# A change to a kernel

A Trainium2 kernel in Tile for eight cores. Each change is traced through the code before it is run; then its result is given, and at the end why.

## The inputs

From the reference program:

~~~python
D_MODEL = 1024
BATCH = 1
SEQ = 256
DEPTH = 2
D_CONV = D_MODEL
CONV_GROUPS = 8
SHORT_CONV_K = 3
D_RNN = D_MODEL
RNN_HEADS = 4
RNN_HEAD_DIM = D_RNN // RNN_HEADS
RNN_CONV_K = 4
LRU_C = 8.0
N_BRANCH = 2
D_FF = 2816
D_IN = 3 * D_CONV + 2 * D_RNN + N_BRANCH * D_MODEL
SPLITS = (D_CONV, 2 * D_CONV, 3 * D_CONV, 3 * D_CONV + D_RNN, 3 * D_CONV + 2 * D_RNN)
ALPHA = (2.0 * DEPTH) ** 0.25
BETA = (8.0 * DEPTH) ** -0.25
LN_EPS = 1e-5
kernel_name = "hybrid_shortconv_rglru_macaron_deepnorm"
_drawn_inputs = setup_float32
def setup_float32(seed: int = 0) -> dict:
    key = jax.random.key(0)
    ks = jax.random.split(key, 20)
    f32 = jnp.float32
    nrm = lambda k, shape, scale: jax.random.normal(k, shape, f32) * scale
    x = jax.random.normal(ks[0], (BATCH, SEQ, D_MODEL), f32)
    w_in = nrm(ks[1], (DEPTH, D_MODEL, D_IN), D_MODEL ** -0.5)
    b_merge = nrm(ks[2], (DEPTH, N_BRANCH * D_MODEL), 0.1)
    sc_w = nrm(ks[3], (DEPTH, SHORT_CONV_K, D_CONV), SHORT_CONV_K ** -0.5)
    rc_w = nrm(ks[4], (DEPTH, RNN_CONV_K, D_RNN), RNN_CONV_K ** -0.5)
    rc_b = nrm(ks[5], (DEPTH, D_RNN), 0.02)
    rg_w = nrm(ks[6], (DEPTH, 2, RNN_HEADS, RNN_HEAD_DIM, RNN_HEAD_DIM), RNN_HEAD_DIM ** -0.5)
    rg_b = nrm(ks[7], (DEPTH, 2, D_RNN), 0.1)
    u = jax.random.uniform(ks[8], (DEPTH, D_RNN), f32, 0.9, 0.999)
    s_a = u ** (1.0 / LRU_C)
    a_param = jnp.log(s_a) - jnp.log1p(-s_a)
    w_out_conv = nrm(ks[9], (DEPTH, D_CONV, D_MODEL), D_CONV ** -0.5)
    w_out_rnn = nrm(ks[10], (DEPTH, D_RNN, D_MODEL), D_RNN ** -0.5)
    w_o = nrm(ks[11], (DEPTH, D_MODEL, D_MODEL), BETA * D_MODEL ** -0.5)
    ffn_w1 = nrm(ks[12], (DEPTH, 2, D_MODEL, 2 * D_FF), D_MODEL ** -0.5)
    ffn_w2 = nrm(ks[13], (DEPTH, 2, D_FF, D_MODEL), BETA * D_FF ** -0.5)
    ln_g = 1.0 + nrm(ks[14], (DEPTH, 3, D_MODEL), 0.02)
    ln_b = nrm(ks[15], (DEPTH, 3, D_MODEL), 0.02)
    return {"x": x, "w_in": w_in, "b_merge": b_merge, "sc_w": sc_w, "rc_w": rc_w,
            "rc_b": rc_b, "rg_w": rg_w, "rg_b": rg_b, "a_param": a_param,
            "w_out_conv": w_out_conv, "w_out_rnn": w_out_rnn, "w_o": w_o,
            "ffn_w1": ffn_w1, "ffn_w2": ffn_w2, "ln_g": ln_g, "ln_b": ln_b}
def setup_float32(seed=0):
    import zlib
    import numpy as np
    out = dict(_drawn_inputs(seed))
    spreads = {}
    factors = {'b_merge': 5.035, 'rc_b': 3.927, 'rg_b': 8.0}
    for name, (base, spread) in spreads.items():
        noise = np.random.default_rng([zlib.crc32(name.encode()), seed]).standard_normal(out[name].shape)
        drawn = base * np.exp(spread * noise) if base else spread * noise
        out[name] = __import__('jax').numpy.asarray(drawn.astype(out[name].dtype))
    for name, factor in factors.items():
        out[name] = (out[name] * factor).astype(out[name].dtype)
    return out
def setup_inputs():
    return {k: jnp.asarray(v).astype(jnp.bfloat16) for k, v in setup_float32(0).items()}
~~~

## The kernel

This version passes the check below.

~~~python
from concourse import mybir, bass
from concourse.masks import make_identity
BF = mybir.dt.bfloat16
F32 = mybir.dt.float32
I32 = mybir.dt.int32
ALU = mybir.AluOpType
AF = mybir.ActivationFunctionType
ALL = ("core_a", "core_b", "hbm")
PAIR = ("core_a", "core_b")
G8 = [list(range(8))]
D = 1024
DFF = 2816
FS = DFF // 8
ALPHA = 4.0 ** 0.25
EPS = 1e-5
ALPHA_HI = 1.4140625
MAGIC = float(0x5F3759DF)
C0, C1, C2 = 1.87661283, -1.25212918, 0.37551654
MM = 62
LV = 127
LEAD = 1700
class Mark:
    def __init__(self, eng, fl):
        self.eng, self.fl = eng, fl
    def __getattr__(self, name):
        f = getattr(self.eng, name)
        def call(*a, **k):
            i = f(*a, **k)
            if self.fl.on:
                self.fl.marks.append((self.fl.end, i))
            return i
        return call
class Flow:
    def __init__(self):
        self.free = {}
        self.procs = []
        self.ev = {}
        self.n = 0
        self.cur = None
        self.fill = None
        self.on = False
        self.end = 0.0
        self.marks = []
        self.resv = {}
    def spawn(self, gen, vt=0.0, prio=0, h=None):
        self.n += 1
        p = [vt, prio, self.n, gen, None, h if h is not None else (self.cur[5] if self.cur else 0)]
        self.procs.append(p)
        c = self.cur
        self._advance(p)
        self.cur = c
    def _advance(self, p):
        self.cur = p
        try:
            p[4] = next(p[3])
        except StopIteration:
            self.procs.remove(p)
    def fire(self, name, delay=0.0):
        self.ev[name] = self.cur[0] + delay
    def run(self):
        while self.procs:
            best = None
            for p in self.procs:
                r = p[4]
                if r[0] == "wait":
                    if r[1] not in self.ev:
                        continue
                    start = max(p[0], self.ev[r[1]])
                else:
                    start = max(p[0], self.free.get(r[0], 0.0))
                    if r[0] == "DMA" and len(r) > 3:
                        for t in sorted(self.resv.values()):
                            if start + r[1] > t and start < t + 700:
                                start = t + 730
                key = (start, p[1], p[0], p[2])
                if best is None or key < best[0]:
                    best = (key, start, p)
            assert best is not None, [p[4] for p in self.procs]
            _, start, p = best
            r = p[4]
            if r[0] == "wait":
                p[0] = start
            else:
                eng, dur = r[0], r[1]
                self.start = start
                if eng == "PE" and self.fill:
                    self.fill(self.free.get("PE", 0.0), start, dur)
                self.free[eng] = self.end = start + dur
                p[0] = start + (r[2] if len(r) > 2 else dur + 200)
            self._advance(p)
def input_shard_spec():
    return {
        "sc_w": (None, None, ALL),
        "rc_w": (None, None, PAIR),
        "rc_b": (None, PAIR),
        "rg_w": (None, None, PAIR, None, "hbm"),
        "rg_b": (None, None, ALL),
        "a_param": (None, ALL),
        "w_out_conv": (None, None, ALL),
        "w_out_rnn": (None, None, ALL),
        "w_o": (None, ALL, None),
        "ffn_w2": (None, None, ALL, None),
    }
def kernel(tc, ins, outs):
    nc = tc.nc
    out = outs[0]
    pid = nc.sync.partition_id()
    vpid = nc.vector.partition_id()
    gpid = nc.gpsimd.partition_id()
    fl = Flow()
    V, S, P, T = Mark(nc.vector, fl), Mark(nc.scalar, fl), nc.gpsimd, Mark(nc.tensor, fl)
    Sync = mybir.DependencyInfo(mybir.DependencyClass.Sync, mybir.DependencyReason.DATA)
    E = mybir.EngineType
    with tc.sbuf_pool(name="w", bufs=1) as wp, tc.sbuf_pool(name="act", bufs=2) as ap, tc.psum_pool(
        name="ps", bufs=7
    ) as pp, tc.psum_pool(name="warm", bufs=1) as warmp, tc.manual_schedule(engines={E.PE, E.Activation, E.DVE, E.Pool, E.SP}):
        def bank(shape, dt=F32):
            return pp.tile(shape, dt, name="ps", tag="ps")
        wz = wp.tile([128, 512], BF, name="wz")
        V.memset(wz[:], 0.0)
        wps = warmp.tile([128, 512], F32, name="wps")
        cols = []
        def keep_warm(free, start, dur):
            t = free
            while t + 260 < start - 500:
                if sum(n for at, n in cols if at > t - 3400) < 3600:
                    nc.tensor.matmul(wps[:], wz[:, 0:128], wz[:], start=True, stop=True)
                    cols.append((t, 512))
                t += 260
            cols.append((start + dur / 2, dur / MM * 128))
        mm = T.matmul
        xtok = [ap.tile([128, D], BF, name=f"xtok{h}", tag="asrc", bufs=3) for h in (0, 1)]
        xin = ins["x"][0].rearrange("(h p) f -> p h f", p=128)
        nc.sync.dma_start(out=xtok[0][:], in_=xin[:, 0])
        apar = wp.tile([2, 128], BF, name="apar")
        nc.scalar.dma_start(out=apar[:], in_=ins["a_param"][:, :])
        nc.scalar.dma_start(out=xtok[1][:], in_=xin[:, 1])
        ident = wp.tile([128, 128], BF, name="ident")
        make_identity(nc, ident[:])
        ones = wp.tile([128, 128], BF, name="ones")
        V.memset(ones[:], 1.0 / D)
        al = wp.tile([128, 2, 128], BF, name="al")
        ahi = ALPHA_HI
        V.tensor_scalar(al[:, 0], ident[:], ahi, None, ALU.mult)
        V.tensor_scalar(al[:, 1], ident[:], ALPHA - ahi, None, ALU.mult)
        prm1 = wp.tile([96, 128], BF, name="prm1")
        prm2 = wp.tile([36, 128], BF, name="prm2")
        P.memset(prm2[:], 0.0)
        nc.gpsimd.dma_start(out=prm1[0:48], in_=ins["ln_g"].rearrange("l i (t p) -> (l i t) p", p=128))
        nc.gpsimd.dma_start(out=prm1[48:96], in_=ins["ln_b"].rearrange("l i (t p) -> (l i t) p", p=128))
        nc.gpsimd.dma_start(out=prm2[0:16], in_=ins["rc_w"].rearrange("l i (t p) -> (l i t) p", p=128))
        nc.gpsimd.dma_start(out=prm2[16:20], in_=ins["rc_b"].rearrange("l (t p) -> (l t) p", p=128))
        nc.gpsimd.dma_start(out=prm2[20:26], in_=ins["sc_w"].rearrange("l i p -> (l i) p"))
        nc.gpsimd.dma_start(out=prm2[28:32], in_=ins["rg_b"].rearrange("l g p -> (l g) p"))
        nc.gpsimd.dma_start(
            out=prm2[32:36],
            in_=ins["b_merge"].rearrange("l (g c) -> (l g) c", g=2)[:, bass.ds(gpid * 128, 128)],
        )
        W1, W2, WIN, RG, WOC, WOR, WO = {}, {}, {}, {}, {}, {}, {}
        for l in (0, 1):
            for s in (0, 1):
                W1[l, s] = wp.tile([128, 2, 8, FS], BF, name=f"w1_{l}{s}")
                W2[l, s] = wp.tile([128, 3, D], BF, name=f"w2_{l}{s}")
                V.memset(W2[l, s][0:32, 2, :], 0.0)
        def load(dur, name, dst, src):
            yield "DMA", dur, dur, 1
            i = nc.sync.dma_start(out=dst, in_=src)
            best = None
            for m in reversed(fl.marks):
                if fl.start > 9000 and m[0] <= fl.start - LEAD and (best is None or m[0] > best[0]):
                    best = m
            if best is not None:
                tc.add_manual_dep(i.ins, best[1].ins.name, Sync, reason="pace")
            if name is not None:
                fl.fire(name, 2000)
        def load_ffn(l, s):
            src = ins["ffn_w1"][l, s].rearrange("(k p) c -> p k c", p=128)
            for gu in (0, 1):
                for k in (0, 4):
                    yield from load(
                        1100,
                        ("w1", l, s, gu) if k else None,
                        W1[l, s][:, gu, k : k + 4, :],
                        src[:, k : k + 4, bass.ds(pid * FS + gu * DFF, FS)],
                    )
            src2 = ins["ffn_w2"][l, s]
            yield from load(
                1590, None, W2[l, s][:, 0:2, :], src2[0:256].rearrange("(k p) c -> p k c", p=128)
            )
            yield from load(600, ("w2", l, s), W2[l, s][32:128, 2, :], src2[256:352])
        def load_mix(l):
            src = ins["w_in"][l].rearrange("(k p) c -> p k c", p=128)
            seg = {}
            WIN[l] = seg
            xr = wp.tile([128, 8, 256], BF, name=f"wxr{l}")
            seg["xe"], seg["xo"] = xr[:, :, 0:128], xr[:, :, 128:256]
            for k in (0, 4):
                yield from load(
                    800,
                    ("xe", l) if k else None,
                    xr[:, k : k + 4, :],
                    src[:, k : k + 4, bass.ds((pid // 2) * 256 + 3 * D, 256)],
                )
            fl.fire(("xo", l), 2000)
            RG[l] = wp.tile([128, 2, 2, 128], BF, name=f"rg{l}")
            for g in (0, 1):
                yield from load(
                    370, ("rg", l) if g else None, RG[l][:, g], ins["rg_w"][l, g, 0].rearrange("(k p) c -> p k c", p=128)
                )
            for n, o in (("c", D), ("v", 2 * D), ("b", 0), ("y", 4 * D), ("ga", 5 * D), ("gb", 6 * D)):
                t = wp.tile([128, 8, 128], BF, name=f"w{n}{l}")
                seg[n] = t[:]
                for k in (0, 4):
                    yield from load(
                        730,
                        (n, l) if k else None,
                        t[:, k : k + 4, :],
                        src[:, k : k + 4, bass.ds(pid * 128 + o, 128)],
                    )
            WOC[l] = wp.tile([128, 8, 128], BF, name=f"woc{l}")
            yield from load(1460, ("woc", l), WOC[l][:], ins["w_out_conv"][l].rearrange("(k p) c -> p k c", p=128))
            WOR[l] = wp.tile([128, 8, 128], BF, name=f"wor{l}")
            yield from load(1460, ("wor", l), WOR[l][:], ins["w_out_rnn"][l].rearrange("(k p) c -> p k c", p=128))
            WO[l] = wp.tile([128, D], BF, name=f"wo{l}")
            yield from load(760, ("wo", l), WO[l][:], ins["w_o"][l])
        def loader():
            yield from load_ffn(0, 0)
            yield from load_mix(0)
            yield from load_ffn(0, 1)
            yield from load_ffn(1, 0)
            yield from load_mix(1)
            yield from load_ffn(1, 1)
        A2A, AGX, UA, UB = {}, {}, {}, {}
        for h in (0, 1):
            UA[h] = wp.tile([128, 8, 128], BF, name=f"ua{h}")
            UB[h] = wp.tile([128, 8, 128], BF, name=f"ub{h}")
            for s in (0, 1, 2):
                A2A[s, h] = wp.tile([128, 8, 128], BF, name=f"a2a{s}{h}")
                AGX[s, h] = wp.tile([128, 8, 128], BF, name=f"agx{s}{h}")
        shared = [t[:] for d in (A2A, AGX, UA, UB) for t in d.values()]
        sp = wp.tile([128, 2], F32, name="sp")
        tw = wp.tile([128, 1], F32, name="tw")
        for _ in range(5):
            T.matmul(wps[:], wz[:, 0:128], wz[:], start=True, stop=True)
        pap = bank([128, 2], BF)
        T.transpose(pap[:], apar[:], ident[0:2, 0:2])
        S.activation(sp[:], pap[:], AF.Softplus, scale=-1.0)
        S.activation(tw[:], sp[:, 0:1], AF.Tanh)
        cp4 = wp.tile([128, 2], F32, name="cp4")
        cm4 = wp.tile([128, 2], F32, name="cm4")
        cm8 = wp.tile([128, 2], F32, name="cm8")
        P.tensor_scalar(cp4[:], sp[:], 4.0, None, ALU.mult)
        P.tensor_scalar(cm4[:], sp[:], -4.0, None, ALU.mult)
        P.tensor_scalar(cm8[:], sp[:], -8.0, None, ALU.mult)
        X, XHL = {}, {}
        lnp = wp.tile([128, 2, 2, 3, 8], F32, name="lnp")
        chp = wp.tile([128, 36], F32, name="chp")
        hb = wp.tile([128, 8], F32, name="hb")
        DSC = {l: wp.tile([128, 3, 128], BF, name=f"dsc{l}") for l in (0, 1)}
        DRC = {l: wp.tile([128, 2, 4, 128], BF, name=f"drc{l}") for l in (0, 1)}
        CV = {l: wp.tile([128, 2 + 256], BF, name=f"cv{l}") for l in (0, 1)}
        XB = {l: wp.tile([128, 2, 3 + 256], BF, name=f"xb{l}") for l in (0, 1)}
        for l in (0, 1):
            V.memset(CV[l][:, 0:2], 0.0)
            V.memset(XB[l][:, :, 0:3], 0.0)
        def start(h):
            yield "PE", 500, 800
            pt = bank([128, 8, 128], BF)
            for f in range(8):
                T.transpose(pt[:, f, :], xtok[h][:, f * 128 : (f + 1) * 128], ident[:])
            xg = wp.tile([128, 8, 8, 16], BF, name=f"x0_{h}")
            e = "V" if h == 0 else "ACT"
            yield e, 1100
            (V.tensor_copy if h == 0 else S.copy)(
                xg[:].rearrange("p r f j -> p f r j"), pt[:].rearrange("p f (r j) -> p f r j", j=16)
            )
            X[h] = xg[:].rearrange("p r f j -> p r (f j)")
            fl.spawn(start_res(h), fl.cur[0])
            yield from half(h)
        def start_res(h):
            yield "V", 200
            xa = ap.tile([128, 128], BF, name="xb", tag="xb", bufs=4)
            V.tensor_copy(xa[:], X[h][:, bass.ds(vpid, 1), :].rearrange("p a f -> p (a f)"))
            XHL[h] = (xa[:], None)
        def params():
            yield "PE", 250, 500
            pt = bank([128, 128], BF)
            T.transpose(pt[:, 0:36], prm2[:], ident[0:36, 0:36])
            pt1 = bank([128, 128], BF)
            T.transpose(pt1[:, 0:96], prm1[:], ident[0:96, 0:96])
            yield "V", 350
            V.tensor_copy(chp[:], pt[:, 0:36])
            V.tensor_copy(lnp[:].rearrange("p a l i t -> p (a l i t)"), pt1[:, 0:96])
            V.tensor_scalar(hb[:], chp[:, 28:36], 0.5, None, ALU.mult)
            fl.spawn(diags(), fl.cur[0])
        def diags():
            for l in (0, 1):
                if l:
                    yield "wait", ("ua", 0, 0)
                for t in (0, 1):
                    yield "POOL", 1300
                    w = chp[:, l * 8 + t : l * 8 + t + 7 : 2].unsqueeze(2).to_broadcast([128, 4, 128])
                    P.tensor_tensor(DRC[l][:, t], ident[:].unsqueeze(1).to_broadcast([128, 4, 128]), w, ALU.mult)
                if l == 0:
                    fl.fire("par")
                yield "POOL", 1000
                w = chp[:, 20 + l * 3 : 23 + l * 3].unsqueeze(2).to_broadcast([128, 3, 128])
                P.tensor_tensor(DSC[l][:], ident[:].unsqueeze(1).to_broadcast([128, 3, 128]), w, ALU.mult)
        cm = tc.collective(replica_groups=G8, shared_outs=shared, sems=32)
        cc = cm.__enter__()
        sem_i = [0]
        def xchg(dst, src, made, **kw):
            yield "POOL", 100, 450
            fl.resv[id(dst)] = fl.cur[0]
            s = cc.sems[sem_i[0]]
            sem_i[0] += 1
            cc.remote_dma_broadcast_einops(dst[:], src, remote_sem=s, **kw)
            cc.wait_inc(s, 16, acquire=[dst[:]])
            yield "DMA", 730, 1130
            fl.resv.pop(id(dst))
        def a2a(dst, src, made):
            return xchg(dst, src, made, rearrange="R p S f -> S p R f")
        def gather(dst, src, made):
            return xchg(dst, src, made, repeat="R p f -> S p R f")
        def expect(dst, delay):
            fl.resv[id(dst)] = fl.cur[0] + delay
        def rsqrt(v, y, t, p, dur):
            yield "V", dur, dur + LV
            V.tensor_scalar(y.bitcast(I32), v.bitcast(I32), -0.5, MAGIC, ALU.mult, ALU.add)
            yield "V", dur, dur + LV
            V.tensor_tensor(t, y, y, ALU.mult)
            yield "V", dur, dur + LV
            V.tensor_tensor(t, t, v, ALU.mult)
            yield "V", dur, dur + LV
            V.tensor_scalar(p, t, C2, C1, ALU.mult, ALU.add)
            yield "V", dur, dur + LV
            V.tensor_tensor(t, p, t, ALU.mult)
        def evac(dst, src, scale, eng):
            if eng == "ACT":
                return S.activation(dst, src, AF.Copy, scale=scale)
            return V.tensor_scalar(dst, src, scale, None, ALU.mult)
        def reduce_ln(l, s, h, po, scale):
            expect(A2A[s, h], 1300)
            src = ap.tile([128, 8, 8, 16], BF, name="asrc", tag="asrc", bufs=3)
            o = src[:].rearrange("p r f j -> p f r j")
            yield "ACT", 480, 0
            evac(o[:, 0:4], po[0][:].rearrange("p f (r j) -> p f r j", j=16), scale, "ACT")
            yield "V", 600
            made = evac(o[:, 4:8], po[1][:].rearrange("p f (r j) -> p f r j", j=16), scale, "V")
            rv = A2A[s, h]
            yield from a2a(rv, src[:].rearrange("p r f j -> p r (f j)"), made)
            yield "PE", 11 * MM, 11 * MM + 250
            sm = bank([128, 128])
            xh, xl = XHL[h]
            mm(sm[:], al[:, 0], xh, start=True, stop=False)
            mm(sm[:], al[:, 1], xh, start=False, stop=False)
            if xl is not None:
                mm(sm[:], al[:, 0], xl, start=False, stop=False)
            for r in range(8):
                i = mm(sm[:], ident[:], rv[:, r, :], start=False, stop=(r == 7))
            zz = ap.tile([128, 2, 128], BF, name="zz")
            yield "ACT", 160, 0
            S.activation(zz[:, 1], sm[:], AF.Square)
            yield "ACT", 160, 360
            S.copy(zz[:, 0], sm[:])
            yield "PE", 8 * 25, 0
            st = bank([128, 2, 16])
            for f in range(8):
                i = mm(st[:], ones[:], zz[:, :, f * 16 : f * 16 + 16], start=(f == 0), stop=(f == 7))
            expect(AGX[s, h], 2900)
            yield "V", 200, 450
            z = ap.tile([128, 8, 16], F32, name="z")
            V.tensor_copy(z[:].rearrange("p f j -> p (f j)"), sm[:])
            mu2 = ap.tile([128, 16], F32, name="mu2")
            yield "ACT", 64, 210
            S.activation(mu2[:], st[:, 0], AF.Square)
            v = ap.tile([128, 16], F32, name="v")
            yield "V", 85, 0
            V.scalar_tensor_tensor(v[:], st[:, 1], EPS, mu2[:], ALU.add, ALU.subtract)
            mu = ap.tile([128, 16], F32, name="mu")
            yield "V", 80, 210
            V.tensor_copy(mu[:], st[:, 0])
            g = lnp[:, 0, l, s, :].unsqueeze(2).to_broadcast([128, 8, 16])
            b = lnp[:, 1, l, s, :].unsqueeze(2).to_broadcast([128, 8, 16])
            zc = ap.tile([128, 8, 16], F32, name="zc")
            zg = ap.tile([128, 8, 16], F32, name="zg")
            yield "POOL", 870, 0
            P.tensor_tensor(zc[:], z[:], mu[:].unsqueeze(1).to_broadcast([128, 8, 16]), ALU.subtract)
            P.tensor_tensor(zg[:], zc[:], g, ALU.mult)
            zg_at = fl.free["POOL"] + 200
            y = ap.tile([128, 16], F32, name="y")
            t = ap.tile([128, 16], F32, name="t")
            pq = ap.tile([128, 16], F32, name="pq")
            yield from rsqrt(v[:], y[:], t[:], pq[:], 85)
            yield "V", 85, 85 + LV
            V.scalar_tensor_tensor(y[:], t[:], C0, y[:], ALU.add, ALU.mult)
            fl.cur[0] = max(fl.cur[0], zg_at)
            zn = ap.tile([128, 8, 16], F32, name="zn")
            yield "V", 200, 200 + LV
            V.tensor_tensor(zn[:], zg[:], y[:].unsqueeze(1).to_broadcast([128, 8, 16]), ALU.mult)
            xb = ap.tile([128, 8, 16], BF, name="xb", bufs=4)
            yield "V", 200
            made = V.tensor_tensor(xb[:], zn[:], b, ALU.add)
            fl.spawn(next_res(h, zn, b, xb), fl.cur[0] + 200, 2)
            yield from gather(AGX[s, h], xb[:].rearrange("p f j -> p (f j)"), made)
            X[h] = AGX[s, h]
        def next_res(h, zn, b, xb):
            yield "POOL", 400, 400
            xr = ap.tile([128, 8, 16], F32, name="xr")
            P.tensor_tensor(xr[:], zn[:], b, ALU.add)
            yield "POOL", 400, 400
            xl = ap.tile([128, 8, 16], BF, name="xl", bufs=4)
            P.tensor_tensor(xl[:], xr[:], xb[:], ALU.subtract)
            XHL[h] = (xb[:].rearrange("p f j -> p (f j)"), xl[:].rearrange("p f j -> p (f j)"))
        def mm8(dst, w, x, last=True):
            for k in range(8):
                i = mm(dst, w(k), x[:, :, k * 16 : k * 16 + 16], start=(k == 0), stop=(k == 7))
        def ffn(l, s, h, ls):
            x = X[h]
            w1, w2 = W1[l, s], W2[l, s]
            key = ("ffn", l, s, h)
            pg = bank([128, 3, 128])
            yield "wait", ("w1", l, s, 0)
            for m, o in enumerate((0, 128, 224)):
                yield "PE", 8 * MM, 8 * MM
                mm8(pg[:, m, :], lambda k: w1[:, 0, k, o : o + 128], x)
            sg = ap.tile([128, 3, 128], F32, name="sg")
            hh = ap.tile([128, 3, 128], BF, name="hh")
            def silu():
                th = sg
                yield "ACT", 371
                S.activation(th[:], pg[:], AF.Tanh, scale=0.5)
                yield "V", 469
                V.scalar_tensor_tensor(sg[:], th[:], 1.0, pg[:], ALU.add, ALU.mult)
                fl.fire(key + ("sg",))
            fl.spawn(silu(), fl.cur[0] + 250)
            pu = bank([128, 3, 128])
            yield "wait", ("w1", l, s, 1)
            for m, o in enumerate((0, 128, 224)):
                yield "PE", 8 * MM, 8 * MM
                mm8(pu[:, m, :], lambda k: w1[:, 1, k, o : o + 128], x)
                def gate(m=m):
                    yield "wait", key + ("sg",)
                    yield "V", 200
                    V.tensor_tensor(hh[:, m], sg[:, m], pu[:, m, :], ALU.mult)
                    fl.fire(key + (m,))
                if m == 2:
                    fl.spawn(gate_all(key, hh, sg, pu), fl.cur[0] + 250)
            po = [bank([128, 4, 128]), bank([128, 4, 128])]
            yield "wait", ("w2", l, s)
            expect(A2A[ls, h], 3100)
            for k in range(3):
                yield "wait", key + (k,)
                yield "PE", 8 * MM, 8 * MM
                for f in range(8):
                    i = mm(
                        po[f // 4][:, f % 4, :],
                        w2[:, k, f * 128 : f * 128 + 128],
                        hh[:, k, :],
                        start=(k == 0 and f % 4 == 0),
                        stop=(k == 2 and f % 4 == 3),
                    )
            fl.cur[0] += 200
            yield from reduce_ln(l, ls, h, po, 0.25)
        def gate_all(key, hh, sg, pu):
            yield "wait", key + ("sg",)
            for m in range(3):
                yield "V", 200
                V.tensor_tensor(hh[:, m], sg[:, m], pu[:, m, :], ALU.mult)
                fl.fire(key + (m,))
        HLAST = {}
        def rnn(l, h):
            x = X[h]
            xb = XB[l]
            t0 = h * 128
            px = bank([128, 2, 128])
            yield "wait", ("xe", l)
            for i, n in enumerate(("xe", "xo")):
                yield "PE", 8 * MM, 8 * MM
                mm8(px[:, i, :], lambda k: WIN[l][n][:, k, :], x)
            fl.cur[0] += 250
            fl.fire(("inproj", l, h))
            yield "ACT", 260
            S.copy(xb[:, :, 3 + t0 : 131 + t0], px[:])
            yield "wait", "par"
            pc = [bank([128, 128]), bank([128, 128])]
            yield "PE", 8 * MM, 8 * MM + 250
            for t in (0, 1):
                for i in range(4):
                    k = mm(pc[t][:], DRC[l][:, t, i, :], xb[:, t, t0 + i : t0 + i + 128], start=(i == 0), stop=(i == 3))
            xc = ap.tile([128, 2, 128], BF, name="xc")
            yield "ACT", 160, 0
            S.activation(xc[:, 0, :], pc[0][:], AF.Identity, bias=chp[:, 16 + l * 2 : 17 + l * 2])
            yield "V", 200
            V.tensor_scalar(xc[:, 1, :], pc[1][:], chp[:, 17 + l * 2 : 18 + l * 2], None, ALU.add)
            yield "wait", ("rg", l)
            pr = bank([128, 128])
            pi = bank([128, 128])
            yield "PE", 4 * MM, 4 * MM + 250
            for k in (0, 1):
                mm(pr[:], RG[l][:, 1, k, :], xc[:, k, :], start=(k == 0), stop=(k == 1))
            for k in (0, 1):
                i = mm(pi[:], RG[l][:, 0, k, :], xc[:, k, :], start=(k == 0), stop=(k == 1))
            thr = ap.tile([128, 128], F32, name="thr")
            yield "ACT", 160
            S.activation(thr[:], pr[:], AF.Tanh, scale=0.5, bias=hb[:, l * 2 + 1 : l * 2 + 2])
            tl = ap.tile([128, 128], F32, name="tl")
            yield "ACT", 200, 200
            S.activation(tl[:], thr[:], AF.Tanh, scale=cp4[:, l : l + 1], bias=cp4[:, l : l + 1])
            e2 = ap.tile([128, 128], F32, name="e2")
            yield "ACT", 200, 200
            S.activation(e2[:], thr[:], AF.Exp, scale=cm8[:, l : l + 1], bias=cm8[:, l : l + 1])
            thi = ap.tile([128, 128], F32, name="thi")
            yield "ACT", 160, 160
            S.activation(thi[:], pi[:], AF.Tanh, scale=0.5, bias=hb[:, l * 2 : l * 2 + 1])
            a = ap.tile([128, 128], F32, name="a")
            yield "ACT", 200, 0
            S.activation(a[:], thr[:], AF.Exp, scale=cm4[:, l : l + 1], bias=cm4[:, l : l + 1])
            expect(UB[h], 3000)
            m2 = ap.tile([128, 128], F32, name="m2")
            yield "V", 200, 200 + LV
            V.scalar_tensor_tensor(m2[:], e2[:], 1.0, tl[:], ALU.add, ALU.mult)
            if h == 0:
                V.memset(m2[:, 0:1], 1.0)
            vq = ap.tile([128, 128], F32, name="vq")
            y = ap.tile([128, 128], F32, name="ym")
            own = xc[:, bass.ds(vpid % 2, 1), :].rearrange("p a f -> p (a f)")
            def gated():
                yield "V", 200, 200 + LV
                V.scalar_tensor_tensor(vq[:], thi[:], 1.0, own, ALU.add, ALU.mult)
                yield "V", 200, 200 + LV
                V.scalar_tensor_tensor(vq[:], vq[:], 0.5, m2[:], ALU.mult, ALU.mult)
                yield "V", 200, 200 + LV
                V.tensor_tensor(vq[:], vq[:], y[:], ALU.mult)
                fl.fire(("q", l, h))
            t = ap.tile([128, 128], F32, name="tm")
            pq = ap.tile([128, 128], F32, name="pm")
            r = rsqrt(m2[:], y[:], t[:], pq[:], 200)
            yield next(r)
            yield next(r)
            fl.spawn(gated(), fl.cur[0])
            yield from r
            bb = ap.tile([128, 128], F32, name="bb")
            yield "wait", ("q", l, h)
            yield "V", 200, 200 + LV
            V.scalar_tensor_tensor(bb[:], t[:], C0, vq[:], ALU.add, ALU.mult)
            hs = ap.tile([128, 128], F32, name="hs")
            if h:
                yield "wait", ("hs", l)
            yield "V", 320
            V.tensor_tensor_scan(hs[:], a[:], bb[:], 0.0 if h == 0 else HLAST[l][:, 127:128], ALU.mult, ALU.add)
            HLAST[l] = hs
            if h == 0:
                fl.fire(("hs", l))
            ub = ap.tile([128, 128], BF, name="ubs")
            yield "wait", ("gl", l, h)
            yield "V", 200
            made = V.scalar_tensor_tensor(ub[:], hs[:], 0.5, GL[h][:], ALU.mult, ALU.mult)
            yield from gather(UB[h], ub[:], made)
            fl.fire(("ub", l, h))
        GL, TG = {}, {}
        def conv(l, h):
            x = X[h]
            cv = CV[l]
            t0 = h * 128
            yield "wait", ("inproj", l, h)
            fl.cur[0] -= 250
            pcv = bank([128, 4, 128])
            for i, n in enumerate(("c", "v", "b", "y")):
                yield "wait", (n, l)
                yield "PE", 8 * MM, 8 * MM
                mm8(pcv[:, i, :], lambda k: WIN[l][n][:, k, :], x)
            fl.spawn(conv2(l, h, pcv), fl.cur[0] + 250, 1)
            pga = bank([128, 2, 128])
            for i, n in enumerate(("ga", "gb")):
                yield "wait", (n, l)
                yield "PE", 8 * MM, 8 * MM
                mm8(pga[:, i, :], lambda k: WIN[l][n][:, k, :], x)
            fl.cur[0] += 250
            tgab = ap.tile([128, 2, 128], F32, name="tgab")
            for i in (0, 1):
                yield "ACT", 160, 160
                S.activation(tgab[:, i, :], pga[:, i, :], AF.Tanh, scale=0.5, bias=hb[:, 4 + l * 2 + i : 5 + l * 2 + i])
            TG[h] = tgab
            fl.fire(("tg", l, h))
        def conv2(l, h, pcv):
            cv = CV[l]
            t0 = h * 128
            csb = ap.tile([128, 3, 128], F32, name="csb")
            yield "ACT", 160
            S.copy(csb[:, 0], pcv[:, 0, :])
            yield "V", 200
            V.tensor_tensor(cv[:, 2 + t0 : 130 + t0], csb[:, 0], pcv[:, 1, :], ALU.mult)
            yield "ACT", 260, 0
            S.copy(csb[:, 1:3], pcv[:, 2:4, :])
            pc = bank([128, 128])
            expect(UA[h], 1100)
            yield "PE", 3 * MM, 3 * MM + 250
            for i in range(3):
                k = mm(pc[:], DSC[l][:, i, :], cv[:, t0 + i : t0 + i + 128], start=(i == 0), stop=(i == 2))
            ua = ap.tile([128, 128], BF, name="uas")
            yield "V", 200
            made = V.tensor_tensor(ua[:], csb[:, 1], pc[:], ALU.mult)
            fl.spawn(send_ua(l, h, ua, made), fl.cur[0], 0)
            yb = csb[:, 2]
            y2 = ap.tile([128, 128], F32, name="y2")
            yield "ACT", 200
            S.activation(y2[:], yb, AF.Square)
            yield "V", 200
            V.scalar_tensor_tensor(y2[:], y2[:], 1.0 / 0.044715, yb, ALU.add, ALU.mult)
            tg = ap.tile([128, 128], F32, name="tg")
            yield "ACT", 200
            S.activation(tg[:], y2[:], AF.Tanh, scale=0.7978845608028654 * 0.044715)
            gl = ap.tile([128, 128], F32, name="gl")
            yield "V", 200
            V.scalar_tensor_tensor(gl[:], tg[:], 1.0, yb, ALU.add, ALU.mult)
            GL[h] = gl
            fl.fire(("gl", l, h))
        def send_ua(l, h, ua, made):
            yield from gather(UA[h], ua[:], made)
            fl.fire(("ua", l, h))
        def mixer(l, h):
            fl.spawn(conv(l, h), fl.cur[0], 1)
            me = fl.cur
            yield from rnn(l, h)
            py = bank([128, 2, 128])
            mmt = ap.tile([128, 2, 128], F32, name="mm")
            for i, (w, u, n, wn) in enumerate(((WOC[l], UA[h], "ua", "woc"), (WOR[l], UB[h], "ub", "wor"))):
                yield "wait", (n, l, h)
                yield "wait", (wn, l)
                yield "PE", 8 * MM, 8 * MM
                for r in range(8):
                    k = mm(py[:, i, :], w[:, r, :], u[:, r, :], start=(r == 0), stop=(r == 7))
            yield "wait", ("tg", l, h)
            fl.cur[0] += 250
            yield "V", 330
            V.scalar_tensor_tensor(mmt[:], TG[h][:], 1.0, py[:], ALU.add, ALU.mult)
            m = ap.tile([128, 128], BF, name="m")
            expect(A2A[1, h], 2000)
            yield "V", 200
            V.tensor_tensor(m[:], mmt[:, 0], mmt[:, 1], ALU.add)
            yield "wait", ("wo", l)
            po = [bank([128, 4, 128]), bank([128, 4, 128])]
            yield "PE", 8 * MM, 8 * MM + 200
            for f in range(8):
                k = mm(po[f // 4][:, f % 4, :], WO[l][:, f * 128 : f * 128 + 128], m[:], start=True, stop=True)
            yield from reduce_ln(l, 1, h, po, 0.5)
        def half(h):
            for l in (0, 1):
                yield from ffn(l, 0, h, 0)
                yield from mixer(l, h)
                yield from ffn(l, 1, h, 2)
            ot = ap.tile([128, 2, 512], BF, name="ot", tag="asrc", bufs=3)
            for k, e in ((0, "ACT"), (1, "V")):
                pt = bank([128, 4, 128], BF)
                xf = ap.tile([128, 4, 128], BF, name=f"xf{k}", tag="sg", bufs=2)
                yield "V", 330, 200
                V.tensor_copy(
                    xf[:].rearrange("p f (r j) -> p f r j", j=16),
                    X[h][:].rearrange("p r (f j) -> p f r j", j=16)[:, k * 4 : k * 4 + 4],
                )
                yield "PE", 4 * MM, 4 * MM
                for f in range(4):
                    T.transpose(pt[:, f, :], xf[:, f, :], ident[:])
                yield e, 600, 0
                pf = pt[:].rearrange("p f t -> p (f t)")
                (S.copy if e == "ACT" else V.tensor_copy)(ot[:, k], pf)
                (nc.sync if h == 0 or k else nc.scalar).dma_start(
                    out=out[0, h * 128 : h * 128 + 128, k * 512 : k * 512 + 512], in_=ot[:, k]
                )
        fl.fill = keep_warm
        fl.on = True
        fl.spawn(loader(), 3000.0, prio=1)
        fl.spawn(params(), 10500.0)
        for h in (0, 1):
            fl.spawn(start(h), 4700.0, h=h)
        fl.run()
        cm.__exit__(None, None, None)
~~~

## The check

Each version is built for the chip and then run in the instruction-level simulator with its race detector on. The run must end, and the outputs must be finite and agree with the reference within bounds. A version can fail by a data race, a semaphore race, a deadlock, NaN or inf, wrong values, a read of memory that it has not written, or a refusal by the build. The simulator fills memory that was never written with NaN and refuses most reads of bytes that still belong to an earlier tile. Tile gives a tile its slot at its first write; tiles of one tag take their slots in the order in which the code first writes them, while other ready work may be reordered; a deadlock over slots is found when the kernel is built.

## Change 1, to the kernel above

~~~diff
--- before.py
+++ after.py
@@ -72,7 +72,7 @@
                         for t in sorted(self.resv.values()):
                             if start + r[1] > t and start < t + 700:
                                 start = t + 730
-                key = (start, p[1], p[0], p[2])
+                key = (start, p[1], -p[5], p[0], p[2])
                 if best is None or key < best[0]:
                     best = (key, start, p)
             assert best is not None, [p[4] for p in self.procs]
~~~

### Trace

1. The diff has one hunk, in `Flow.run`. `key = (start, p[1], p[0], p[2])` becomes `key = (start, p[1], -p[5], p[0], p[2])`. It names no buffer, bank, semaphore, tag or shape. `p[5]` is the half number, so equal start and equal priority now favour h=1. It alters only the order in which instructions are emitted.

2. Legality: `spawn` always fills `p[5]` with an integer (`h`, the parent's value, or 0), so `-p[5]` is valid and `key` stays comparable. `p[2]` is still the unique last field, so the generators are never compared. This closes.

3. First ties by hand. `start(0)` and `start(1)` are both spawned at 4700 and both ask for `"PE", 500, 800`. Both have start 4700 and prio 0. The old key resolved this by `p[2]`, so h=0 went first. The new key compares 0 with -1, so h=1 takes PE 4700-5200 and h=0 takes 5200-5700. The h=1 copy is on ACT from 5500 and that half is ready at 6800. The h=0 copy is on V from 6000 and that half is ready at 7300.

4. FFN of layer 0. The loader starts at 3000 and its second piece ends at 5200, so `("w1",0,0,0)` fires at 7200. Half 1 takes PE at 7200. At 7696 and 8192 both halves tie and half 1 wins, ending `pg` at 8688. Half 0 runs two `pg` passes to 9680. Half 1 was woken at 9400, ties at 9680, wins, and does `pu` until 11168. Only then does half 0 finish `pg`, at 11664. The lead is therefore kept, not evened out.

5. A middle stretch: `("w2",0,0)` is ready at 11590. Half 1 runs `po` from 11914 and ends near 13900, so its a2a takes POOL near 15500, after the second `diags` step. Half 0 runs `pu` until about 14890 and `po` from about 15540 to 17030, and reaches its a2a near 18000. Half 1 leads by about 2400.

6. Does one half need the other's data? The scan does: `if h: yield "wait", ("hs", l)` holds half 1 until half 0 sets `HLAST`. That edge closes, with no KeyError. `UA`, `UB`, `A2A`, `AGX`, `GL` and `TG` are kept per half.

7. `XB[l]` is shared, with 3+256 columns. Its writers are the memset of columns 0:3 and `S.copy(xb[:, :, 3 + t0 : 131 + t0], px[:])`, which covers 3:131 for h=0 and 131:259 for h=1. Its reader `xb[:, t, t0 + i : t0 + i + 128]` takes, for h=1, 128:256 at i=0, 129:257 at i=1, 130:258 at i=2 and 131:259 at i=3. Columns 128, 129 and 130 therefore come only from half 0's copy. Before this read the generator waits on `("xe", l)` and `"par"`; neither is fired by half 0's copy. Emission order alone put that copy first.

8. Which comes first now? Half 1 enters `mixer(0, 1)` with a lead of about 2400. Its `px` takes 992, then 250, then the copy at 260 plus 200, and PE may still be in one 496 pass of `conv`, so its convolution is emitted about 2000 after entry. `par` fired near 15700 and is no obstacle. Half 0 enters 2400 later and needs another 992+250 before its copy, about 3650 after half 1's entry. The read is emitted some 1600 before the write. The first such read is at l=0, i=0.

9. Can Tile repair the order? Dependencies follow traced accesses: a read traced ahead of the write becomes a write-after-read edge, so half 0's copy waits for the read. There is no data race. `XB` has its slot through the memset, and each `XB[l]` has a name of its own in `w`, the pool opened first, so the three columns hold no earlier tile's data; they were never written.

10. `CV[l]` repeats the pattern: h=1 reads 128:256 first, and columns 128:130 are written only by half 0's `cv[:, 2 + t0 : 130 + t0]`. A second fault of the same kind follows.

11. Are PSUM slots a possible earlier fault? Each half's FFN needs `pg`, `pu` and two `po`; `pg` and `pu` are drained by ACT and V without later PE work. The hand trace shows no cycle before step 8, though the full count over seven slots was not formed.

12. Forecast: the read of unwritten columns 128:131 of `XB[0]` by half 1's convolution is met first, on the emitted order itself. NaN is the nearest rival label for the same fault.

Verdict before the run: it reads memory that it has not written, or goes out of bounds (chance of passing: 4 in 100).

### Result

The version read memory that it had not written, or went out of bounds.

~~~text
concourse.bass_interp.WorkerFailure: Worker process crashed during simulation: 1 (exit code 1), 3 (exit code 1), 4 (exit code 1), 5 (exit code 1), 6 (exit code 1), 7 (exit code 1), 8 (exit code 1)
Worker 1 raised RuntimeError: Attempt to read data for sbuf tensor xb0_197 (id: 53) accessed memory that's partially uninitialized
(The other workers' errors are in this exception's `raised`, and on stderr.)
~~~

## Trying a fix

Steps 7 and 8 found it: worker 1 names `xb0_197` (id 53), that is `XB[0]`, where half 1 reads columns 128:131 before half 0's copy. Step 10 names the twin in `CV`. The message prints only worker 1's error in full. Each half 1 convolution needs an event fired after half 0's write.

~~~diff
--- before.py
+++ after.py
@@ -483,5 +483,8 @@
             yield "ACT", 260
             S.copy(xb[:, :, 3 + t0 : 131 + t0], px[:])
+            fl.fire(("xb", l, h))
             yield "wait", "par"
+            if h:
+                yield "wait", ("xb", l, 0)
             pc = [bank([128, 128]), bank([128, 128])]
             yield "PE", 8 * MM, 8 * MM + 250
@@ -592,7 +595,10 @@
             yield "V", 200
             V.tensor_tensor(cv[:, 2 + t0 : 130 + t0], csb[:, 0], pcv[:, 1, :], ALU.mult)
+            fl.fire(("cv", l, h))
             yield "ACT", 260, 0
             S.copy(csb[:, 1:3], pcv[:, 2:4, :])
             pc = bank([128, 128])
+            if h:
+                yield "wait", ("cv", l, 0)
             expect(UA[h], 1100)
             yield "PE", 3 * MM, 3 * MM + 250
~~~

Both events fire only after half 0's write is emitted, so the reads of `XB` and `CV` follow it in both layers. Half 0 never waits for half 1, so the generators have no cycle. At either wait half 1's `px` and `pcv` are already drained. The risk is a deadlock over the seven PSUM slots or the two-slot tags once both halves run close together, since that interleaving is not counted in full. The semaphore count stays 32. Chance of passing: 77 in 100.

The patched version passed the check.

The run confirms that events `("xb", l, 0)` and `("cv", l, 0)` cure the fault with the new tie rule kept; it was not run on a chip. The `CV` pair was not tested alone. Half 1 gives up convolving before half 0's writes. Its second wait could also stand right after its own `cv` product. "At either wait half 1's `px` and `pcv` are already drained" is false: at the first, `conv` may still be filling `pcv`.

## Why change 1 failed

The rule is Tile's: dependencies follow the traced order, so a read emitted before its only writer gets no data from it.

Nothing in `rnn` tied half 1's read to half 0's copy before the change. What protected it was the tie-break: with equal `p[0]`, the first tie fell to `p[2]`, and half 0 went first.

A chip would be harmed too, by the code: half 1 would convolve whatever bytes stand there instead of half 0's last three tokens (not run).

The trace in hindsight. Steps 7 and 8 decided it. Recounting confirms the 7200, 9680, 11914 and 13900 times and `"par"` at 15714.

Step 1's "It alters only the order in which instructions are emitted" is false: the modelled times also decide how many matmuls `keep_warm` emits and which instruction each load's "pace" dependency names, so the new key can change those too. They play no part in this fault.

Step 5's "about 2400" is rounded low: the two sends take POOL at 15514 and 18028, a lead of 2514. Step 8 carries it into "about 3650"; with 2514 that sum would be 2514+992+250 = 3756, and the order is unchanged.

Step 11 left the seven-slot count unformed. The failing version reached the simulation, so its build found no deadlock, and the patched version passed as well. The result also settles the label left open in step 12. Step 10's `CV[l]` fault follows from the code, but no run showed it alone; the patched version orders that read too.

To carry over. When a change alters the order in which a Python-side scheduler emits Tile instructions, list each buffer one half writes and the other reads, and check that something firmer than a tie-break emits the write first: an event between generators, or the order of the code within one.
